# A change to a kernel

A Trainium2 kernel in raw Bass. Each change is traced through the code before it is run; then its result is given, and at the end why.

## The inputs

From the reference program:

~~~python
D_MODEL = 1024
BATCH = 1
SEQ = 512
DEPTH = 1
CHUNK = 64
Q_BLOCK = 128
PLE_DIM = 256
EPS = 1e-6
NEG_INF = -1e30
MLA_HEADS = 8
MLA_Q_RANK = 256
MLA_KV_RANK = 128
MLA_NOPE = 64
MLA_ROPE = 32
MLA_QK = MLA_NOPE + MLA_ROPE
MLA_V = 64
ROPE_THETA = 10000.0
DIFF_HEADS = 4
DIFF_QK = 64
DIFF_V = 2 * DIFF_QK
MIX_WIDTH = MLA_HEADS * MLA_V + DIFF_HEADS * DIFF_V
NUM_BUCKETS = 32
MAX_DISTANCE = 1024
D_FF = 2816
CONV_WIDTH = 3
OFF_Q_LAT = 0
OFF_KV_LAT = OFF_Q_LAT + MLA_Q_RANK
OFF_K_ROPE = OFF_KV_LAT + MLA_KV_RANK
OFF_DIFF_Q = OFF_K_ROPE + MLA_ROPE
OFF_DIFF_K = OFF_DIFF_Q + DIFF_HEADS * 2 * DIFF_QK
OFF_DIFF_V = OFF_DIFF_K + DIFF_HEADS * 2 * DIFF_QK
IN_COLS = OFF_DIFF_V + DIFF_HEADS * DIFF_V
ATT_HEADS = 8
ATT_HEAD_DIM = 128
KV_LATENT = 256
IDX_HEADS = 8
IDX_DIM = 64
TOPK_MAX = 256
ATT_SCALE = ATT_HEAD_DIM ** -0.5
INDEX_SCALE = (IDX_HEADS ** -0.5) * (IDX_DIM ** -0.5)
DN_HEADS = 8
DN_DK = 128
DN_DV = 128
CONV_WIDTH_2 = 4
N_GROUPS = 4
EXPERT_TOPK = 2
def setup_inputs(seed=0):
    out = dict(first_inputs(seed))
    for name, value in second_inputs(seed + 1).items():
        if name != "x":
            out[name + "_2"] = value
    return out
def setup_inputs(seed=0):
    import zlib
    import numpy as np
    out = dict(_drawn_inputs(seed))
    spreads = {}
    factors = {'q_lat_norm_g': 4.518,
     'kv_lat_norm_g': 3.022,
     'mla_q_norm_g': 3.865,
     'mla_k_norm_g': 3.995,
     'lambda_q2': 7.09,
     'conv_b': 4.727,
     'ple_norm_g': 2.765,
     'b_ada_2': 3.912,
     'kv_norm_g_2': 22.82,
     'dn_norm_g_2': 22.091}
    for name, (base, spread) in spreads.items():
        noise = np.random.default_rng([zlib.crc32(name.encode()), seed]).standard_normal(out[name].shape)
        drawn = base * np.exp(spread * noise) if base else spread * noise
        out[name] = jnp.asarray(drawn.astype(out[name].dtype))
    for name, factor in factors.items():
        out[name] = (out[name] * factor).astype(out[name].dtype)
    return out
~~~

## The kernel

This version passes the check below. Parts that the changes do not touch are left out, as marked.

~~~python
import math
from collections import Counter
from contextlib import ExitStack
import numpy as np
import concourse.bass as bass
from concourse import mybir
ALU = mybir.AluOpType
ACT = mybir.ActivationFunctionType
AX = mybir.AxisListType
F32 = mybir.dt.float32
I32 = mybir.dt.int32
P = 128
SEQ, D = 512, 1024
# ... lines 14 to 18 left out
DIFF_H, DIFF_QK, DIFF_V = 4, 64, 128
# ... lines 20 to 43 left out
BIG = -3e38
# ... lines 45 to 59 left out
CONSTS, N_CONST = layout([
# ... lines 61 to 63 left out
    ("cos", NT * 16), ("sin", NT * 16), ("chunk_mask", 512), ("causal_mask", 512),
# ... lines 65 to 73 left out
def shape_constants():
# ... lines 75 to 86 left out
    put("chunk_mask", diag)
# ... lines 88 to 112 left out
def build(nc, t, out):
    SC1 = [nc.dram_tensor("relative_bias_lines", (P, DIFF_H, 640), F32, kind="Internal").ap(),
# ... lines 115 to 117 left out
    with ExitStack() as ctx:
        def sem(name):
            return ctx.enter_context(nc.semaphore(name))
# ... lines 121 to 145 left out
        def const(name, *dims):
            a, n = CONSTS[name]
            v = cst[:, a:a + n]
            return v.rearrange("p (a b) -> p a b", a=dims[0]) if dims else v
# ... lines 150 to 155 left out
        ident = const("ident")
# ... lines 157 to 163 left out
        stat8 = tiny(16)
        neg_max = tiny(8)
# ... lines 166 to 168 left out
        eps_col, ln_eps_col = tiny(1), tiny(1)
# ... lines 170 to 200 left out
        diff_bias = S1["kT"].rearrange("p a b -> p (a b)")[:, 0:4 * 512].rearrange("p (a b) -> p a b", a=4)
        diff_o = S1["v"]
        diff_s = [S1["s"][:, j, :] for j in range(4)] + [S1["lat"].rearrange("p a b -> p (a b)")[:, j * SEQ:(j + 1) * SEQ]
# ... lines 204 to 217 left out
        S4 = areas([("yT", (8, SEQ)), ("dnT", (8, SEQ)), ("q", (HG, SEQ)), ("k", (HG, SEQ)), ("v", (HG, SEQ)),
                    ("z", (NT, HG * DH))]
                   + [(n, (HG, P)) for n in ("tmp", "decay", "A", "AT", "qk", "qkT", "k_tail", "k_bg", "v_b",
                                             "X", "XT", "L0", "L1", "u", "wT", "state")]
# ... lines 222 to 240 left out
        yb = place(CONSTS["chunk_mask"][0], 2, D)
# ... lines 242 to 266 left out
        wide = flat_T[:, 928:928 + NT * 32].rearrange("p (a b) -> p a b", a=NT)
        picked = flat_T[:, 1152:1152 + 2 * NT * 32].rearrange("p (j a b) -> p j a b", j=2, a=NT)
        over_by = flat_T[:, 1408:1408 + EXPERTS * NT].rearrange("p (a b) -> p a b", a=EXPERTS)
        selected = flat_T[:, 1536:1536 + NT * 32].rearrange("p (a b) -> p a b", a=NT)
        slot_past = flat_T[:, 1088:1088 + BLOCKS]
        slot_hot = xg.rearrange("p (a b) -> p a b", a=2 * NT)
        pairs_of = place(M0 + 3 * D, EXPERTS, EXPERTS)
        assert BLOCKS == EXPERTS
        ints = ctx.enter_context(nc.sbuf_tensor("ints", [P, 3 * BLOCKS + SPARE + 1], I32))
        slot_token = ints[:, 0:BLOCKS]
        order_i = ints[:, BLOCKS:2 * BLOCKS + SPARE]
        slot_to = ints[:, 2 * BLOCKS + SPARE:3 * BLOCKS + SPARE]
        spare_i = ints[:, 3 * BLOCKS + SPARE:3 * BLOCKS + SPARE + 1]
        banks = [ctx.enter_context(nc.psum_tensor(f"bank{i}", [P, 512], F32)) for i in range(8)]
        dve_full, dve_free = sem("dve_ring_full"), sem("dve_ring_free")
        act_full, act_free = sem("act_ring_full"), sem("act_ring_free")
        loaded = sem("inputs_loaded")
        x_loaded = sem("x_loaded")
        p_loaded = sem("p_loaded")
        ln_loaded = sem("ln_rows_loaded")
        ln2_loaded = sem("ln_rows_2_loaded")
        route_loaded = sem("route_weights_loaded")
        w_full = [sem(f"weights_in_slot{i}") for i in range(SLOTS)]
        w_free = sem("weights_used_early")
        dve_step, act_step, pool_step = sem("dve_step"), sem("act_step"), sem("pool_step")
        var_ready, std_ready = sem("variance_ready"), sem("deviation_ready")
        tp_ready = sem("rows_to_transpose_ready")
        s_ready, e_ready, p_ready = sem("scores_masked"), sem("scores_exp"), sem("probabilities_ready")
        silu_in, silu_out = sem("conv_ready"), sem("silu_ready")
        sig_out, sig_used = sem("gates_ready"), sem("gates_used")
        to_act, from_act = sem("dve_to_act"), sem("act_to_dve")
        to_pe = sem("dve_to_pe")
        to_pool, from_pool = sem("dve_to_pool"), sem("pool_to_pe")
        line_out, bias_in = sem("bias_line_written"), sem("bias_loaded")
        x_spilled = sem("x_rows_written")
        expand_loaded = sem("expansion_weights_loaded")
        items = []
        def w3(ap):
            return ap.rearrange("(k p) n -> p k n", p=P)
        def item(name, *loads):
            items.append((name, loads))
        def slot_view(n, k, width, extra=0):
            return place(ring + (n % SLOTS) * SLOT + extra, k, width)
        def add(name, src, k, width):
            n = len(items)
            item(name, (slot_view(n, k, width), w3(src)))
        W = {k: v[0] if len(v.shape) > 2 or k.startswith("w_") else v for k, v in t.items()}
        for name, a, b in (("lat", 0, LAT), ("dq", LAT, LAT + 512), ("dk", LAT + 512, LAT + 1024),
                           ("dv", LAT + 1024, LAT + 1536)):
            add(name, W["w_in"][:, a:b], KD, b - a)
        for c in range(12):
            add("ada", W["w_ada_2"][:, c * 512:(c + 1) * 512], KD, 512)
        for c in range(2):
            add("out", W["w_out"][:, c * 512:(c + 1) * 512], KD, 512)
# ... lines 321 to 363 left out
        mark = {}
        units = [(h, q) for h in range(8) for q in range(NT)]
        diff_units = [(h, q) for h in range(DIFF_H) for q in range(NT)]
# ... lines 367 to 399 left out
        xt_full, xt_taken, x_scaled = sem("x_turned"), sem("x_turned_taken"), sem("x_scaled")
        x_gathered = sem("x_gathered")
        x_back, x_grown = sem("x_rows_read_back"), sem("x_rows_times_alpha")
        mod_written, mod_back = sem("modulation_written"), sem("modulation_by_row")
        place_full = [sem(f"expert_weights_in_place{i}") for i in range(PLACES)]
        gate_full, up_full, silu_done, hb_ready = (sem(n) for n in ("gate_full", "up_full", "silu_done", "hidden"))
        ht_full, ht_taken, y_full = sem("hidden_turned"), sem("hidden_turned_taken"), sem("y_full")
        y0_taken, y1_taken = sem("y_left_taken"), sem("y_right_taken")
        y_stored = [sem(f"y_stored{i}") for i in range(2)]
        y_back = [sem(f"y_gathered{q}") for q in range(NT)]
        x_done, out_stored = sem("x_done"), sem("out_stored")
        tables_ready, experts_known = sem("tables_ready"), sem("experts_known")
        slots_known = sem("slots_known")
# ... lines 413 to 441 left out
        def _(pe):
            done = Counter()
            nxt = Counter()
            def bank(ring_name):
                n = done[ring_name]
# ... lines 447 to 450 left out
            def full(last, ring_name):
                done[ring_name] += 1
                last.then_inc(dve_full if ring_name == "dve" else act_full, 1)
            def taken(ring_name):
                pe.wait_ge(dve_free if ring_name == "dve" else act_free, done[ring_name])
# ... lines 456 to 461 left out
            def used(ring_name=None):
                item_done.append((dve_full, done["dve"]) if ring_name == "dve" else (act_full, done["act"]))
# ... lines 464 to 500 left out
            def biases():
                to_wait(to_pe)
                for h in range(DIFF_H):
# ... lines 504 to 508 left out
            def modulation_sums(c):
# ... lines 510 to 516 left out
                mark["ada", c] = done["act"]
            def modulation(c):
                pe.wait_ge(act_free, mark["ada", c])
# ... lines 520 to 541 left out
            def head_turns(G, width):
# ... lines 543 to 549 left out
                mark["heads", u] = done["act"]
            def expand(q):
                lq = [latT[:, k, q * P:(q + 1) * P] for k in range(3)]
                b = bank("dve")
                full(product(b[:, :], [(lq[k], wq[:, k, 0:512]) for k in range(2)]), "dve")
                b = bank("dve")
                full(product(b[:, 0:256], [(lq[k], wq[:, k, 512:768]) for k in range(2)]), "dve")
                for a in range(2):
                    b = bank("dve")
                    full(product(b[:, :], [(lq[2], wkv[:, 0, a * 512:(a + 1) * 512])]), "dve")
            expand(0)
            for q in range(NT):
                modulation_sums(2 * q)
                head_turns(8, QK)
                modulation(2 * q)
                modulation_sums(2 * q + 1)
                if q < NT - 1:
                    expand(q + 1)
                head_turns(8, QK)
                modulation(2 * q + 1)
            taken("act")
            def attention(name, qT, kT, K, v_of, out_of, pT):
                nbuf = pT.shape[1]
                def scores(n):
                    h, q = units[n]
                    b = bank("dve")
                    full(product(b[:, 0:(q + 1) * P], [(qT[0:K, h, q * P:(q + 1) * P],
                                                        kT[0:K, h, 0:(q + 1) * P])]), "dve")
                def turns(n):
                    h, q = units[n]
                    to_wait(p_ready)
                    src = sbuf[:, n % 3, :]
                    turn("act", [src[:, k * P:(k + 1) * P] for k in range(q + 1)])
                    mark[name, "T", n] = done["act"]
                def values(h):
                    b = bank("dve")
                    pe.wait_ge(act_free, mark[name, "T", 4 * h + 3])
                    o = out_of(b, h)
                    for k in range(NT):
                        last = pe.matmul(o[:, k * P:SEQ], v_of(k, h), pT[:, h % nbuf, k, k * P:SEQ],
                                         start=(k == 0), stop=(k == NT - 1))
                    full(last, "dve")
                    mark[name, "PV", h] = done["dve"]
                sbuf = (S1 if name == "mla" else S3)["s"]
                N = len(units)
                scores(0)
                scores(1)
                for n in range(N + 1):
                    if n + 2 < N:
                        scores(n + 2)
                    if name == "mla" and n % 4 == 0 and n // 4 < 4:
                        modulation_sums(8 + n // 4)
                    if name == "mla" and n % 4 == 2 and n // 4 < 4:
                        modulation(8 + n // 4)
                    if n >= 1 and units[n - 1][1] == NT - 1:
                        values(units[n - 1][0])
                    if n < N:
                        turns(n)
                taken("dve")
            attention("mla", hT, S1["kT"], QK,
                      lambda k, h: S1["v"][:, k, h * 64:(h + 1) * 64],
                      lambda b, h: b[64 * (h % 2):64 * (h % 2) + 64, :], S1["pT"])
            for q in range(NT):
                head_turns2 = head_turns
                for _ in range(2):
                    to_wait(tp_ready)
                    u = nxt["unit"]
                    nxt["unit"] += 1
                    turn("act", [heads[:, u % 2, a * P:(a + 1) * P] for a in range(4)])
                    mark["heads", u] = done["act"]
            taken("act")
            def diff_scores(n):
                if n >= len(diff_units):
                    return
                h, q = diff_units[n]
                for m in range(2):
                    b = bank("dve")
                    full(product(b[:, 0:(q + 1) * P], [(hT[64 * m:64 * m + 64, h, q * P:(q + 1) * P],
                                                        hT[64 * m:64 * m + 64, 4 + h, 0:(q + 1) * P])]), "dve")
            def diff_turns(n):
                h, q = diff_units[n]
                to_wait(p_ready)
                turn("act", [diff_s[2 * (n % 3)][:, k * P:(k + 1) * P] for k in range(q + 1)])
                mark["diff", "T", n] = done["act"]
            def diff_values(n):
                h, q = diff_units[n]
                b = bank("dve")
                pe.wait_ge(act_free, mark["diff", "T", n])
                full(product(b[:, 0:P], [(S1["pT"][:, n % 2, k, 0:P], S1["dv"][:, k, h * P:(h + 1) * P])
                                         for k in range(q + 1)]), "dve")
                mark["diff", "PV", n] = done["dve"]
            diff_scores(0)
            diff_scores(1)
            diff_scores(2)
# ... lines 644 to 652 stand in the diff
            taken("act")
            for c in range(2):
                by_token("dve", weights("out")[0], S1["yT"], 512)
                used("dve")
            mark["attention added"] = done["dve"]
            xnb = S2["xn"]
            turn_x(True)
            for a, n in ff_chunks:
                for name in ("gate", "up"):
                    by_feature("dve", weights(name)[0], hT, n // P)
                    used("dve")
            taken("dve")
            for c in range(2):
                open_banks = []
                for i, (k0, nk) in enumerate(down_parts):
                    w = weights("down")[0]
                    for q in range(NT):
                        if i == 0:
                            n = done["dve"] + q
                            pe.wait_ge(dve_free, n - 3)
                            open_banks.append(banks[n % 4])
                        for k in range(nk):
                            last = pe.matmul(open_banks[q][:, :], S2["act"][:, k0 + k, q * P:(q + 1) * P],
                                             w[:, k, :], start=(i == 0 and k == 0),
# ... lines 677 to 683 left out
                done["dve"] += 4
# ... lines 685 to 703 left out
            item_done[at_item] = (dve_full, done["dve"])
# ... lines 705 to 721 left out
            for q in range(NT):
                last = pe.matmul(b[:, q * 8:(q + 1) * 8], const("upper"), gdec[:, q, :], start=True, stop=True)
# ... lines 724 to 752 left out
            for g in range(2):
                for part in range(3):
                    w = weights("qkv")[0]
                    for i in range(4):
# ... lines 757 to 760 left out
                        if part:
                            to_wait(to_pe)
                            b = bank("act")
                            full(product(b[:, :], [(const("ones"), flat(S4[("tmp", "decay")[i % 2]]))]), "act")
# ... lines 765 to 779 left out
                for ch in range(NT):
                    cs = slice(ch * P, (ch + 1) * P)
                    if ch == 0:
                        to_wait(to_pe)
                        four("dve", lambda h: B["tmp"][:, h, :], lambda h: const("upper"))
# ... lines 785 to 790 left out
                    mark["AT", g, ch] = done["act"]
                    to_wait(to_pe)
                    for lv in range(6):
                        to_wait(from_pool)
                        turned_at = []
                        for half in HALVES:
                            if lv:
                                pe.wait_ge(dve_free, updated[half[0]])
                                turn("act", [B["X"][:, h, :] for h in half])
                            some("act", half, lambda h: B[f"L{lv % 2}"][:, h, :], lambda h: B["X"][:, h, :])
                            turned_at.append(done["act"])
                        mark["T", g, ch, lv] = done["act"]
# ... lines 803 to 805 left out
                        for half, at_ in zip(HALVES, turned_at):
# ... lines 807 to 811 left out
                            updated[half[0]] = done["dve"]
                        if lv == 2 and ch < NT - 1:
                            to_wait(to_pe)
                            four("dve", lambda h: B["tmp"][:, h, :], lambda h: const("upper"))
# ... lines 816 to 829 left out
            for c in range(2):
# ... lines 831 to 833 left out
                mark["branch", 2 * c] = done["dve"]
# ... lines 835 to 838 left out
                mark["branch", 2 * c + 1] = done["dve"]
# ... lines 840 to 848 left out
            def normal_rows_turned(q):
                to_wait(to_pe)
                mark["x normalised", q] = nxt[to_pe]
                for hf in range(2):
                    turn("dve", [x[:, q, (4 * hf + k) * P:(4 * hf + k + 1) * P] for k in range(4)])
                turned_at[q] = done["dve"]
# ... lines 855 to 872 left out
            mark["x normalised"] = nxt[to_pe]
            routed_rows(3)
            mark["routed"] = done["dve"]
            b = bank("dve")
            to_wait(to_pe)
            pe.matmul(b[:, 0:(NT + 1) * 32], const("upper_strict"), flat(both_and_none), start=True, stop=False)
            for r in range(NT):
                later = b[:, 32 * (r + 1):32 * (NT + 1)].rearrange("p (a b) -> p a b", b=32)
                last = pe.matmul(later, const("ones"), both[:, r:r + 1, :].to_broadcast([P, NT - r, 32]),
# ... lines 882 to 941 left out
        def _(dve):
            n_of = Counter()
            def V(ins, signal=None):
                signal = dve_step if signal is None else signal
                ins.then_inc(signal, 1)
                n_of[signal] += 1
                dve.wait_ge(signal, n_of[signal])
            def take():
                n = n_of["taken"]
                n_of["taken"] += 1
                dve.wait_ge(dve_full, n + 1)
                return banks[n % 4]
            def wait_next(s, n=1):
                n_of["w", s] += n
                dve.wait_ge(s, n_of["w", s])
            tt, ts, stt = dve.tensor_tensor, dve.tensor_scalar, dve.scalar_tensor_tensor
            def inner(v, n):
                return v[:, :, None].to_broadcast([P, v.shape[1], n])
            def over(v, g):
                return v[:, None, :].to_broadcast([P, g, v.shape[1]])
# ... lines 962 to 966 left out
            def norm_heads(dst, src, G, width, gain, sq, signal=None):
                sq = sq[:, 0:G * width].rearrange("p (g d) -> p g d", g=G)
                V(tt(sq, src, src, ALU.mult))
                V(dve.tensor_reduce(stat8[:, 0:G], sq, AX.X, ALU.add))
                scale_var(stat8[:, 0:G], width, EPS, var_ready)
                invert(stat8[:, 0:G])
                V(tt(dst, src, inner(stat8[:, 0:G], width), ALU.mult))
                V(tt(dst, dst, over(gain, G), ALU.mult), signal)
# ... lines 975 to 996 left out
            V(dve.memset(eps_col, EPS))
# ... lines 998 to 1004 left out
            def modulation(c):
                b = take()
                if c in (4, 5, 10, 11):
                    o = gate_rows[:, c // 10, (c % 2) * 512:(c % 2) * 512 + 512]
                    V(stt(o, b[:, :], 1.0, o, ALU.add, ALU.add), dve_free)
                else:
                    j = {0: 0, 1: 1, 3: 2, 4: 3}[c // 2]
                    V(stt(mod[:, j, (c % 2) * 4:(c % 2) * 4 + 4], b[:, 0:4], float(j % 2),
# ... lines 1013 to 1015 left out
            V(dve.tensor_copy(rel_wide[0:BUCKETS, :, :],
                              rel_table[0:BUCKETS, :, None].to_broadcast([BUCKETS, DIFF_H, P])), to_pe)
            for h in range(DIFF_H):
# ... lines 1019 to 1021 left out
            V(dve.tensor_reduce(first_of_32, ident.rearrange("p (a b) -> p b a", b=32)[:, 0, :], AX.X, ALU.add))
            V(dve.tensor_copy(cond_b, inner(cond, 32)), to_pe)
            V(ts(a_neg, a_neg, -1.0, None, ALU.mult))
            V(tt(lam[:, 2:3], lam[:, 0:1], lam[:, 1:2], ALU.subtract))
# ... lines 1026 to 1028 left out
            for a, w, o in ((0, Q_RANK, 0), (Q_RANK, KV_RANK, 4)):
                sq = square[:, 0:NT * w].rearrange("p (g d) -> p g d", g=NT)
                V(tt(sq, lat[:, :, a:a + w], lat[:, :, a:a + w], ALU.mult))
                V(dve.tensor_reduce(stat8[:, o:o + 4], sq, AX.X, ALU.add))
                scale_var(stat8[:, o:o + 4], w, EPS, var_ready if o else None)
            invert(stat8[:, 0:8])
            V(tt(lat[:, :, 0:Q_RANK], lat[:, :, 0:Q_RANK], inner(stat8[:, 0:4], Q_RANK), ALU.mult))
            V(tt(lat[:, :, Q_RANK:384], lat[:, :, Q_RANK:384], inner(stat8[:, 4:8], KV_RANK), ALU.mult), to_pe)
# ... lines 1037 to 1041 left out
            def rope(v, q, signal):
                c = over(const("cos", NT)[:, q, :], 8)
                s = over(const("sin", NT)[:, q, :], 8)
# ... lines 1045 to 1050 left out
                V(tt(t1, r[0], r[1], ALU.subtract))
                V(tt(t2, r[2], r[3], ALU.add), signal)
            def heads_free(u):
                if u >= 2 and ("heads", u - 2) in mark:
                    dve.wait_ge(act_full, mark["heads", u - 2])
            for q in range(NT):
# ... lines 1057 to 1059 left out
                V(dve.tensor_copy(v[:, 0:512], take()[:, :]), dve_free)
                V(dve.tensor_copy(v[:, 512:768], take()[:, 0:256]), dve_free)
                v = v.rearrange("p (g d) -> p g d", g=8)
                norm_heads(v, v, 8, QK, rows("mla_q_norm_g"), square)
                rope(v, q, tp_ready)
                heads_free(u + 1)
                v = heads[:, 1, :].rearrange("p (g d) -> p g d", g=8)
                for a in range(2):
                    b4 = take()[:, :].rearrange("p (a b) -> p a b", a=4)
                    V(dve.tensor_copy(v[:, 4 * a:4 * a + 4, 0:64], b4[:, :, 0:64]))
                    V(dve.tensor_copy(S1["v"][:, q, 256 * a:256 * a + 256].rearrange("p (a b) -> p a b", a=4),
                                      b4[:, :, 64:128]), dve_free)
                if q:
                    modulation(2 * q - 1)
                modulation(2 * q)
                V(dve.tensor_copy(v[:, :, 64:96], over(lat[:, q, 384:416], 8)))
                norm_heads(v, v, 8, QK, rows("mla_k_norm_g"), square)
                rope(v, q, tp_ready)
            modulation(2 * NT - 1)
            def attention(name, s, scale, bias_of, put):
                def score(n):
                    h, q = units[n]
                    w = (q + 1) * P
# ... lines 1083 to 1090 stand in the diff
                    r = row_sum[:, n % 4:n % 4 + 1]
                    V(dve.reciprocal(r, r))
                    V(ts(s[:, n % 3, 0:w], s[:, n % 3, 0:w], r, None, ALU.mult), p_ready)
                N = len(units)
                score(0)
                for n in range(N + 1):
                    if n + 1 < N:
                        score(n + 1)
                    if name == "mla" and n % 4 == 3 and n // 4 < 4:
                        modulation(8 + n // 4)
                    if n < N:
                        share(n)
                    if n >= 5 and (n - 5) % 4 == 0:
                        put(take(), (n - 5) // 4)
                put(take(), 7)
            def put_mla(b, h):
                o = slice(64 * (h % 2), 64 * (h % 2) + 64)
                V(dve.tensor_copy(S1["yT"][o, h // 2, :], b[o, :]), dve_free)
            attention("mla", S1["s"], QK ** -0.5, lambda q: const("chunk_mask")[:, 384 - q * P:512], put_mla)
            for q in range(NT):
                for j, (src, g) in enumerate(((S1["dq"], "diff_q_norm_g"), (S1["dk"], "diff_k_norm_g"))):
                    u = 8 + 2 * q + j
                    heads_free(u)
# ... lines 1114 to 1120 stand in the diff
                w = (q + 1) * P
                if n >= 3:
# ... lines 1123 to 1131 stand in the diff
            diff_score(0)
            diff_score(1)
            for n, (h, q) in enumerate(diff_units):
                if n + 2 < len(diff_units):
                    diff_score(n + 2)
                w, j = (q + 1) * P, 2 * (n % 3)
                wait_next(e_ready, 2)
                V(dve.reciprocal(row_sum[:, j:j + 2], row_sum[:, j:j + 2]))
                s0, s1 = diff_s[j][:, 0:w], diff_s[j + 1][:, 0:w]
                V(ts(s1, s1, row_sum[:, j + 1:j + 2], lam[:, 2:3], ALU.mult, ALU.mult))
                V(stt(s0, s0, row_sum[:, j:j + 1], s1, ALU.mult, ALU.subtract), p_ready)
                if n >= 1:
                    diff_out(n - 1)
            diff_out(len(diff_units) - 1)
            for q in range(NT):
                v = diff_o[:, q, :].rearrange("p (g d) -> p g d", g=4)
                norm_heads(v, v, 4, P, rows("diff_out_norm_g"), square, tp_ready)
            def add_to_x():
                for c in range(2):
                    for q in range(NT):
                        o = x[:, q, c * 512:(c + 1) * 512]
                        V(tt(o, o, take()[:, :], ALU.add), dve_free)
            add_to_x()
            norm_x(S2["xn"], flat(S2["conv"]), column("ffn_norm_g"))
            def conv(b, dst, taps_, w_col, bias, signal):
# ... lines 1157 to 1160 left out
                for back in range(1, taps_):
                    o = dst[:, back:SEQ]
                    V(stt(o, b[:, 0:SEQ - back], w_col(taps_ - 1 - back), o, ALU.mult, ALU.add),
                      signal if back == taps_ - 1 else None)
                V(dve.tensor_copy(stat8[:, 14:15], eps_col), dve_free)
# ... lines 1166 to 1195 left out
            V(dve.tensor_reduce(stat[:, 0:NT], sq, AX.X, ALU.add))
# ... lines 1197 to 1201 left out
            V(tt(u, sm[:, :, 328:336], over(rows("dt_bias_2"), NT), ALU.add))
# ... lines 1203 to 1205 left out
            V(stt(gdec, u, 0.0, au, ALU.max, ALU.add))
            V(tt(gdec, gdec, over(a_neg, NT), ALU.mult), to_pe)
# ... lines 1208 to 1215 left out
            for q in (1, 2, 3):
# ... lines 1217 to 1223 left out
                V(tt(sc, sc, const("causal_mask")[:, 384 - q * P:512], ALU.add))
                for _ in range(TOPK // 8):
                    V(dve.max(top8, sc))
                    V(dve.match_replace(sc, top8, sc, BIG))
                V(ts(S3["sel"][:, q - 1, 0:w], sc, BIG / 2, NEG, ALU.is_gt, ALU.mult))
            def put_dsa(b, h):
                V(dve.tensor_copy(S3["qT"][:, h, :], b[:, :]), dve_free)
            attention("dsa", S3["s"], DH ** -0.5,
                      lambda q: const("causal_mask")[:, 384 - q * P:512] if q == 0
                      else S3["sel"][:, q - 1, 0:(q + 1) * P], put_dsa)
            B = S4
            for g in range(2):
                gh = slice(g * HG, g * HG + HG)
                def result_norm(g, ch, step):
                    if step == 0:
                        V(tt(result_sq, result, result, ALU.mult))
                    if step == 1:
                        V(dve.tensor_reduce(stat8[:, 0:HG], result_sq, AX.X, ALU.add))
                        scale_var(stat8[:, 0:HG], P, EPS, var_ready)
                    if step == 2:
                        invert(stat8[:, 0:HG])
                    if step == 3:
                        V(tt(result, result, inner(stat8[:, 0:HG], P), ALU.mult))
                    if step == 4:
                        V(tt(result, result, over(rows("dn_norm_g_2"), HG), ALU.mult))
# ... lines 1249 to 1251 left out
                for part, name in enumerate("qkv"):
                    for i in range(4):
# ... lines 1254 to 1261 left out
                        if part:
                            wait_next(from_act)
                            V(dve.reciprocal(sq, sq))
                            V(stt(before, before, DH ** -0.5 if part == 1 else 1.0, sq, ALU.mult, ALU.mult))
                def decays_spread(ch):
                    V(dve.tensor_copy(B["tmp"], inner(gdec[:, ch, gh], P)), to_pe)
                def decays_differ(ch):
                    b = take()[:, :].rearrange("p (a b) -> p a b", a=HG)
                    V(tt(B["decay"], inner(gsum[:, ch, gh], P), b, ALU.subtract))
                    V(dve.tensor_copy(g_last[ch % 2], b[:, :, P - 1]), dve_free)
                def decays_bound(ch):
                    V(tt(tail, g_last[ch % 2], gsum[:, ch, gh], ALU.subtract))
                    V(ts(B["decay"], B["decay"], 0.0, None, ALU.min), to_act)
                def decays_end():
                    wait_next(from_act)
                    V(tt(B["decay"], B["decay"], over(const("lower"), HG), ALU.mult))
# ... lines 1278 to 1282 left out
                for ch in range(NT):
# ... lines 1284 to 1286 left out
                    V(tt(B["X"], B["A"], over(const("level0"), HG), ALU.mult))
                    V(tt(B["X"], over(ident, HG), B["X"], ALU.subtract))
                    dve.wait_ge(act_free, mark["AT", g, ch])
                    V(tt(B["XT"], B["AT"], over(const("level0_t"), HG), ALU.mult))
                    V(tt(B["XT"], over(ident, HG), B["XT"], ALU.subtract), to_pe)
                    b = take()[:, :].rearrange("p (a b) -> p a b", a=HG)
                    V(tt(B["qk"], b, B["decay"], ALU.mult))
                    V(dve.tensor_copy(stat8[:, 14:15], eps_col), dve_free)
                    V(dve.tensor_copy(stat8[:, 14:15], eps_col), to_pe)
# ... lines 1296 to 1300 left out
                    for lv in range(6):
                        for half in HALVES:
                            b = take()[:, 0:2 * P].rearrange("p (a b) -> p a b", a=2)
                            o = B["X" if lv < 5 else "XT"][:, half[0]:half[-1] + 1, :]
                            V(tt(o, o, b, ALU.subtract), dve_free)
# ... lines 1306 to 1316 left out
                    V(tt(B["v_b"], B["u"], b, ALU.subtract), dve_free)
# ... lines 1318 to 1345 left out
            def out2_added(q):
                for c in range(2):
                    o = x[:, q, c * 512:(c + 1) * 512]
                    V(tt(S5["tmp"], take()[:, :], gate_rows[:, 0, c * 512:(c + 1) * 512], ALU.mult), dve_free)
                    V(stt(o, o, ALPHA, S5["tmp"], ALU.mult, ALU.add), var_ready if c else None)
# ... lines 1351 to 1354 left out
            V(ts(rev, const("iota")[:, 0:8], -1.0, 16.0, ALU.mult, ALU.add))
            for j in range(2):
                V(ts(token_key[:, j * NT:(j + 1) * NT], const("token"), float(j * SEQ - EMPTY), None, ALU.add))
# ... lines 1358 to 1374 left out
            def first_max(hot_, v, m, width):
                V(dve.tensor_reduce(m, v, AX.X, ALU.max))
                V(tt(hot_, v, inner(m, width), ALU.is_equal))
                V(tt(hot_, hot_, over(rev[:, 0:width], NT), ALU.mult))
                V(dve.tensor_reduce(r_t, hot_, AX.X, ALU.max))
# ... lines 1380 to 1384 left out
            V(dve.tensor_reduce(e_in, selected.rearrange("p q (g e) -> p q e g", g=GROUPS), AX.X, ALU.add))
            first_max(hot[0], e_in, r_m1, 8)
            V(stt(e_in, hot[0], -1e30, e_in, ALU.mult, ALU.add))
# ... lines 1388 to 1394 left out
            V(stt(key, n_of_e, 32.0, const("key_bias"), ALU.mult, ALU.add))
            V(tt(pairs_of, over(key, EXPERTS), inner(key, EXPERTS), ALU.is_gt))
            V(dve.tensor_reduce(place_of, pairs_of, AX.X, ALU.add))
            V(ts(past, place_of, float(SINGLES), float(HALF), ALU.min, ALU.mult))
            V(stt(row_of, place_of, float(HALF), past, ALU.mult, ALU.add))
            V(ts(past, place_of, float(SINGLES), -float(HALF), ALU.is_ge, ALU.mult))
            V(ts(past, past, float(P), None, ALU.add))
            V(tt(jump, n_of_e, past, ALU.subtract))
            V(tt(over_by, inner(jump, NT), over(const("block_start")[:, 0:NT], EXPERTS), ALU.is_gt))
            V(dve.tensor_reduce(spare_n, over_by, AX.X, ALU.add))
            V(dve.tensor_tensor_scan(spare_end, const("ones")[:, 0:32], spare_n, 0.0, ALU.mult, ALU.add))
            V(tt(jump, spare_end, spare_n, ALU.subtract))
            V(stt(jump, jump, float(P), row_of, ALU.mult, ALU.subtract))
            V(stt(jump, jump, float(MAIN * P), past, ALU.add, ALU.subtract))
            V(tt(wide, rank, over(past, NT), ALU.is_ge))
            V(tt(wide, wide, over(jump, NT), ALU.mult))
            V(tt(wide, wide, rank, ALU.add))
            V(tt(wide, wide, over(row_of, NT), ALU.add))
            V(tt(picked, choice_all, wide[:, None, :, :].to_broadcast([P, 2, NT, 32]), ALU.mult))
            V(dve.tensor_reduce(dest_all, picked.rearrange("p j a b -> p (j a) b"), AX.X, ALU.add))
            N2 = 2 * NT
            V(tt(ge, over(const("block_start"), N2), inner(dest_all, BLOCKS + 1), ALU.is_le))
            V(dve.tensor_reduce(count, ge[:, :, 1:BLOCKS + 1], AX.X, ALU.add))
            V(tt(in_block, ge[:, :, 0:BLOCKS], ge[:, :, 1:BLOCKS + 1], ALU.subtract))
            V(tt(in_block, in_block, inner(token_key, BLOCKS), ALU.mult))
            V(stt(place_in, count, -float(P), dest_all, ALU.mult, ALU.add))
            V(tt(slot_hot, over(const("iota"), N2), inner(place_in, P), ALU.is_equal), to_pe)
            V(tt(pairs_of, over(place_of, EXPERTS), inner(const("iota")[:, 0:EXPERTS], EXPERTS), ALU.is_equal))
            V(tt(pairs_of, pairs_of, over(const("iota")[:, 0:EXPERTS], EXPERTS), ALU.mult))
            b = take()[:, 0:BLOCKS]
            V(ts(slot_past, b, float(SEQ - EMPTY), -float(SEQ), ALU.is_ge, ALU.mult))
            V(stt(slot_token, b, float(EMPTY), slot_past, ALU.add, ALU.add), slots_known)
            V(ts(slot_to, b, float(EMPTY), None, ALU.add), dve_free)
            V(dve.tensor_reduce(order_f[:, 0:EXPERTS], pairs_of, AX.X, ALU.add))
            o = pairs_of[:, 0:SPARE, :]
            V(tt(o, over(spare_end, SPARE), inner(const("iota")[:, 0:SPARE], EXPERTS), ALU.is_le))
            V(dve.tensor_reduce(order_f[:, EXPERTS:EXPERTS + SPARE], o, AX.X, ALU.add))
            V(ts(order_i, order_f, float(EXPERTS - 1), None, ALU.min), experts_known)
            V(dve.tensor_copy(spare_i, spare_end[:, EXPERTS - 1:EXPERTS]), tables_ready)
            V(tt(e_tmp[:, :, 0:4], logit[:, :, 0:4], inner(r_g, 4), ALU.subtract), to_act)
            V(tt(r_m2, r_m2, r_m1, ALU.subtract), to_act)
            def gates():
                wait_next(from_act)
                V(dve.tensor_reduce(r_g, e_tmp[:, :, 0:4], AX.X, ALU.add))
# ... lines 1439 to 1475 left out
            for q in range(NT):
                dve.wait_ge(x_grown, q + 1)
                dve.wait_ge(y_back[q], 16)
                V(stt(tail_y, y_of[:, 2 * q, :], gate_of[0][:, q:q + 1], x[:, q, :], ALU.mult, ALU.add))
                V(stt(x[:, q, :], y_of[:, 2 * q + 1, :], gate_of[1][:, q:q + 1], tail_y, ALU.mult, ALU.add), var_ready)
# ... lines 1481 to 1484 left out
        def _(act):
# ... lines 1486 to 1491 left out
            def take():
                n = n_of["taken"]
                n_of["taken"] += 1
                act.wait_ge(act_full, n + 1)
                return banks[4 + n % 4]
            def wait_next(s, n=1):
                n_of["w", s] += n
                act.wait_ge(s, n_of["w", s])
# ... lines 1500 to 1502 left out
            def spread_of(q, junk):
                wait_next(var_ready)
                mean, dev = stat[:, q:q + 1], stat[:, 4 + q:5 + q]
                C(act.activation(junk, x[:, q, :], ACT.Copy, scale=-1.0 / D, accum_out=mean))
                C(act.activation(junk, x[:, q, :], ACT.Square, bias=mean, accum_out=dev))
                C(act.activation(dev, dev, ACT.Sqrt, bias=ln_eps_col, scale=1.0 / D), std_ready)
            def copy_out(dst, src):
                C(act.activation(dst, src, ACT.Copy), act_free)
            act.wait_ge(loaded, 16 * n_loads)
            wait_next(to_act)
            C(act.activation(lam[:, 0:2], lam[:, 0:2], ACT.Exp))
            C(act.activation(a_neg, rows("a_log_2"), ACT.Exp))
            act.wait_ge(dve_free, 3)
            C(act.activation(cond, column("c_2"), ACT.Silu), from_act)
            root(stat[:, 0:NT])
            for name, w in (("lat", LAT), ("dq", 512), ("dk", 512), ("dv", 512)):
                for q in range(NT):
                    copy_out(S1[name][:, q, :], take()[:, 0:w])
            root(stat8[:, 0:8])
            def modulation_part(c):
                copy_out(ada_part[:, c % 2, :], take()[:, :])
            for q in range(NT):
                for j, dst in enumerate((hT, S1["kT"])):
                    modulation_part(2 * q + j)
                    root(stat8[:, 0:8])
                    for a in range(2):
                        copy_out(dst[0:QK, 4 * a:4 * a + 4, q * P:(q + 1) * P],
                                 take()[0:QK, :].rearrange("p (a b) -> p a b", a=4))
            def attention(name, s, pT):
                nbuf = pT.shape[1]
                def exp(n):
                    w = (units[n][1] + 1) * P
                    wait_next(s_ready)
                    v = s[:, n % 3, 0:w]
                    C(act.activation(v, v, ACT.Exp, bias=neg_max[:, n % 4:n % 4 + 1], scale=-1.0,
                                     accum_out=row_sum[:, n % 4:n % 4 + 1]), e_ready)
                def turned(n):
                    h, q = units[n]
                    if h >= nbuf and q == 0:
                        act.wait_ge(dve_full, mark[name, "PV", h - nbuf])
                    copy_out(pT[:, h % nbuf, 0:q + 1, q * P:(q + 1) * P],
                             take()[:, 0:(q + 1) * P].rearrange("p (a b) -> p a b", a=q + 1))
                N = len(units)
                for n in range(N + 1):
                    if n < N:
                        exp(n)
                    if n >= 1:
                        turned(n - 1)
                    if name == "mla" and n % 4 == 0 and n // 4 < 4:
                        modulation_part(8 + n // 4)
            attention("mla", S1["s"], S1["pT"])
            for q in range(NT):
                for j in range(2):
                    root(stat8[:, 0:8])
                    copy_out(hT[:, 4 * j:4 * j + 4, q * P:(q + 1) * P],
                             take()[:, :].rearrange("p (a b) -> p a b", a=4))
            for n in range(len(diff_units) + 1):
                if n < len(diff_units):
                    w = (diff_units[n][1] + 1) * P
                    for m in range(2):
                        j = 2 * (n % 3) + m
                        wait_next(s_ready)
                        v = diff_s[j][:, 0:w]
                        C(act.activation(v, v, ACT.Exp, bias=neg_max[:, j:j + 1], scale=-1.0,
                                         accum_out=row_sum[:, j:j + 1]), e_ready)
                if n >= 1:
                    q = diff_units[n - 1][1]
                    if n >= 3:
                        act.wait_ge(dve_full, mark["diff", "PV", n - 3])
                    copy_out(S1["pT"][:, (n - 1) % 2, 0:q + 1, 0:P],
                             take()[:, 0:(q + 1) * P].rearrange("p (a b) -> p a b", a=q + 1))
            for q in range(NT):
                root(stat8[:, 0:4])
                copy_out(S1["yT"][:, 4:8, q * P:(q + 1) * P], take()[:, :].rearrange("p (a b) -> p a b", a=4))
            root(stat[:, 0:NT])
            for m in range(FT):
                wait_next(silu_in)
                C(act.activation(S2["act"][:, m, :], S2["conv"][:, m % 2, :], ACT.Silu), silu_out)
            root(stat[:, 0:NT])
            for i in range(8):
                if i >= 2:
                    act.wait_ge(sig_used, i - 1)
                C(act.activation(S2["sig"][:, i % 2, :], take()[:, :], ACT.Sigmoid), act_free)
                C(act.activation(stat8[:, 15:16], eps_col, ACT.Copy), sig_out)
            copy_out(S3["k_idx"], take()[:, :])
            for m in range(4):
                copy_out(S3["q_idx"][:, m, :], take()[:, :])
            root(stat[:, 0:NT])
            wait_next(to_act)
# ... lines 1592 to 1594 left out
            C(act.activation(au, au, ACT.Exp, scale=-1.0))
            C(act.activation(au, au, ACT.Ln, bias=const("ones")[:, 0:1]), from_act)
# ... lines 1597 to 1607 left out
            for g in range(2):
                for part, name in enumerate("qkv"):
                    for i in range(4):
                        if part:
                            C(act.activation(flat(B[("tmp", "decay")[i % 2]]), take()[:, :], ACT.Sqrt,
                                             bias=eps_col), act_free)
                            C(act.activation(stat8[:, 15:16], eps_col, ACT.Copy), from_act)
# ... lines 1615 to 1628 left out
                for ch in range(NT):
                    four_out(B["AT"])
                    for lv in range(6):
# ... lines 1632 to 1637 left out
                        if lv == 1 and ch:
                            root(stat8[:, 0:HG])
# ... lines 1640 to 1645 left out
                root(stat8[:, 0:HG])
                result_out(NT - 1)
            for c in range(2):
                for part in range(2):
                    for m in range(4):
                        j = 2 * c + part
                        if j:
                            act.wait_ge(dve_free, mark["branch", j - 1] - 3 + m)
                        C(act.activation(S5["sig"][:, m, :], take()[:, :], ACT.Sigmoid), act_free)
                        C(act.activation(stat8[:, 15:16], eps_col, ACT.Copy), sig_out)
# ... lines 1656 to 1661 left out
            def expert_block(n):
# ... lines 1663 to 1667 left out
                if n == MAIN - 1:
                    act.wait_ge(x_back, 16)
                    for q in range(NT):
                        C(act.activation(x[:, q, :], x[:, q, :], ACT.Copy, scale=2.0 ** 0.25), x_grown)
# ... lines 1672 to 1680 left out
        def _(pool):
            n_of = Counter()
            pool.wait_ge(dve_free, 3 + 2 * NT + 2 * DIFF_H)
            pool.dma_start(bias_line, bias_head).then_inc(line_out, 16)
            pool.wait_ge(line_out, 16)
            pool.wait_ge(dve_full, mark["mla", "PV", 7])
            for h in range(DIFF_H):
                src = bass.AP(tensor=bias_line.tensor, offset=h * 640 + 127,
                              ap=[[DIFF_H * 640 - 1, P], [1, 512]])
                pool.dma_start(diff_bias[:, h, :], src).then_inc(bias_in, 16)
            pool.wait_ge(dve_free, mark["attention added"])
# ... lines 1692 to 1696 left out
            for g in range(2):
                for ch in range(NT):
                    pool.wait_ge(act_free, mark["AT", g, ch])
                    for lv in range(6):
                        if lv >= 2:
                            pool.wait_ge(act_full, mark["T", g, ch, lv - 2])
                        mask = const("levels_t", 6)[:, lv, :][:, None, :].to_broadcast([P, HG, P])
                        pool.tensor_tensor(S4[f"L{lv % 2}"], S4["AT"], mask, ALU.mult).then_inc(from_pool, 1)
            pool.wait_ge(dve_full, mark["branch", 0])
# ... lines 1706 to 1711 left out
            for q in range(NT):
                pool.wait_ge(to_pe, mark["x normalised", q])
# ... lines 1714 to 1751 left out
        def _(sp):
# ... lines 1753 to 1764 left out
            place_free = [(dve_full, mark["branch", 0]), (dve_full, mark["branch", 2]), (dve_full, mark["branch", 3]),
                          item_done[len(items) - 3], item_done[len(items) - 2], (x_spilled, 16 * NT),
                          (to_pe, mark["x normalised"]), (to_pe, mark["x normalised"]), (dve_full, mark["routed"]),
                          item_done[len(items) - 1]]
            def load(i):
                at_ = place_of_load[i]
                if load_after[i] is None:
                    sp.wait_ge(*place_free[at_])
                    if PLACE_AT[at_] == work - NT * D:
                        sp.wait_ge(dve_full, mark["routed"])
# ... lines 1775 to 1827 left out
~~~

## The check

Each version is built for the chip and then run in the instruction-level simulator with its race detector on. The run must end, and the outputs must be finite and agree with the reference within bounds. A version can fail by a data race, a semaphore race, a deadlock, NaN or inf, wrong values, a read of memory that it has not written, or a refusal by the build. The simulator fills memory that was never written with NaN and refuses most reads of bytes that still belong to an earlier tile.

## Change 1, to the kernel above

~~~diff
--- before.py
+++ after.py
@@ -644,9 +644,9 @@
             for n in range(17):
                 if n >= 1:
                     diff_values(n - 1)
+                diff_scores(n + 3)
                 if n < 16:
                     diff_turns(n)
-                diff_scores(n + 3)
             for q in range(NT):
                 to_wait(tp_ready)
                 turn("act", [diff_o[:, q, h * P:(h + 1) * P] for h in range(4)])
@@ -1083,8 +1083,9 @@
                     if n >= 3:
                         dve.wait_ge(act_full, mark[name, "T", n - 3])
                     b = take()
-                    V(stt(s[:, n % 3, 0:w], b[:, 0:w], -scale, bias_of(q), ALU.mult, ALU.subtract), dve_free)
-                    V(dve.tensor_reduce(neg_max[:, n % 4:n % 4 + 1], s[:, n % 3, 0:w], AX.X, ALU.min), s_ready)
+                    V(dve.tensor_tensor_reduce(s[:, n % 3, 0:w], b[:, 0:w], bias_of(q), -scale, -BIG, ALU.add, ALU.min,
+                                               neg_max[:, n % 4:n % 4 + 1]), dve_free)
+                    V(dve.tensor_copy(stat8[:, 14:15], eps_col), s_ready)
                 def share(n):
                     w = (units[n][1] + 1) * P
                     wait_next(e_ready)
@@ -1114,7 +1115,7 @@
                     norm_heads(heads[:, j, 0:512].rearrange("p (g d) -> p g d", g=8),
                                src[:, q, :].rearrange("p (g d) -> p g d", g=8), 8, 64, rows(g), square, tp_ready)
             dve.wait_ge(bias_in, 16 * DIFF_H)
-            V(tt(diff_bias, diff_bias, over(const("chunk_mask"), DIFF_H), ALU.add))
+            V(stt(diff_bias, diff_bias, DIFF_QK ** 0.5, over(const("chunk_mask"), DIFF_H), ALU.mult, ALU.add))
             s = S1["s"]
             def diff_score(n):
                 h, q = diff_units[n]
@@ -1123,9 +1124,9 @@
                     dve.wait_ge(act_full, mark["diff", "T", n - 3])
                 for m in range(2):
                     j = 2 * (n % 3) + m
-                    V(stt(diff_s[j][:, 0:w], take()[:, 0:w], -DIFF_QK ** -0.5, diff_bias[:, h, 384 - q * P:512],
-                          ALU.mult, ALU.subtract), dve_free)
-                    V(dve.tensor_reduce(neg_max[:, j:j + 1], diff_s[j][:, 0:w], AX.X, ALU.min), s_ready)
+                    V(dve.tensor_tensor_reduce(diff_s[j][:, 0:w], take()[:, 0:w], diff_bias[:, h, 384 - q * P:512],
+                                               -DIFF_QK ** -0.5, -BIG, ALU.add, ALU.min, neg_max[:, j:j + 1]), dve_free)
+                V(dve.tensor_copy(stat8[:, 14:15], eps_col), s_ready)
             def diff_out(n):
                 h, q = diff_units[n]
                 V(dve.tensor_copy(diff_o[:, q, h * P:(h + 1) * P], take()[:, 0:P]), dve_free)
~~~

### Trace

1. The diff, hunk by hunk.
 a. PE, diff loop: `diff_scores(n + 3)` moves ahead of `diff_turns(n)`. Touched: the dve bank ring (banks 0-3) and the act ring.
 b. DVE `score(n)` in `attention` (mla and dsa): the `stt` and the `tensor_reduce` become one `tensor_tensor_reduce` that signals `dve_free`, with accumulator `neg_max[:, n % 4:n % 4 + 1]`. A copy into `stat8[:, 14:15]` then signals `s_ready`.
 c. `diff_bias` becomes `diff_bias * DIFF_QK ** 0.5 + chunk_mask`.
 d. DVE `diff_score(n)`: the same fusion, inside `for m in range(2)`. The `stat8` copy that signals `s_ready` stands at the indentation of the `for`, not of its body.

2. Hunk a, bank ring. Can PE now wait for a bank that DVE frees only after `p_ready`? Number the dve banks from the first diff score. `diff_scores(0..2)` take 0-5. Trip 0 takes 6,7 for unit 3. Trip 1 takes 8 for `diff_values(0)` and 9,10 for unit 4. In general trip n takes 3n+5, then 3n+6 and 3n+7. The last needs bank 3n+3 released, which is m=0 of unit n+2. DVE runs `diff_score(n + 2)` at its own trip n before its `p_ready` for n. That call needs the scores of unit n+2 and `mark["diff", "T", n - 1]`, which PE issued on trip n-1. For trip 0, banks 6,7 need banks 2,3, released by `diff_score(1)`. At trip 13, `diff_scores(16)` returns at once. No cycle comes from this move.

3. Hunk a, take order. On the dve ring PE produces S0 S1 S2 S3 V0 S4 V1 and so on. DVE takes score 0, 1, 2, then 3, `diff_out(0)`, 4, `diff_out(1)`. These match. The act ring holds only the turns in this loop, and their order is unchanged.

4. Hunk b, values. The old result is `-scale*b - bias`; the new one is `(b + bias) * -scale`, taking the arguments as scale, then initial value, then the two ops. The bias is therefore multiplied by `scale`: 96^-0.5 = 0.102 for mla, 128^-0.5 = 0.088 for dsa. In both calls the bias is only a mask (`chunk_mask`, `causal_mask`, `sel`), so a large negative entry stays large if `NEG` has the reference's 1e30 size. The line that sets `NEG` is left out. The initial value `-BIG` is 3e38, neutral for a min.

5. Hunk b, operands and order. One input is PSUM (`b`) and the other SBUF, so only one tensor comes from PSUM, as the Trainium skill's PSUM page requires of VectorE. That `tensor_tensor_reduce` accepts these ops is not shown by any printed line. The Vector page states that an op with an accumulator output is two instructions, the main one and an accumulator read. Could ACT read `neg_max` too early? `s_ready` is now raised by the later copy. The same page says a held instruction starts only when every earlier Vector instruction has finished, and here `V` also waits on `dve_free` before that copy. Whether the increment covers the accumulator read is not stated for this call; `conv` follows its own last op with the same kind of trailing copy.

6. Hunk b, counts. mla `score(n)` raises `s_ready` once, and ACT `exp(n)` does one `wait_next(s_ready)`. 32 units give 32 against 32. `dve_free` still rises once per `take()`, so Pool's `3 + 2 * NT + 2 * DIFF_H` and all bank counts hold. The copy writes column 14 of `stat8`; ACT's roots use columns 0:8 and 0:4, and its own dummy writes are in column 15.

7. Hunk c. With DIFF_QK = 64 the factor is 8. The score becomes `(b + 8*bias + mask) * -1/8 = -b/8 - bias - mask/8`. The true bias comes back exactly and only the mask shrinks by eight. `dve.wait_ge(bias_in, 16 * DIFF_H)` stands before it, so the loads have landed.

8. Hunk d, semaphore counts. The producer before: for each m, `tensor_reduce(...)` with `s_ready`, two per unit. The producer now: one `V(dve.tensor_copy(stat8[:, 14:15], eps_col), s_ready)` after the m loop, one per unit. The consumer on ACT is unchanged:
 `for m in range(2): j = 2 * (n % 3) + m; wait_next(s_ready)`, with `n_of["w", s] += n`, so two counts per unit. Let B be the value after mla on both sides (32).

9. Does the shortfall stop anything, given that DVE scores ahead? By hand:
 - `diff_score(0)`, `diff_score(1)`: `s_ready` = B+2.
 - DVE trip 0: `diff_score(2)` gives B+3, then `wait_next(e_ready, 2)`.
 - ACT unit 0: waits B+1 and B+2, both met; `e_ready` rises by 2. DVE passes and raises `p_ready`; PE turns unit 0.
 - DVE trip 1: `diff_score(3)` needs `mark["diff", "T", 0]`, available; `s_ready` = B+4. ACT unit 1 waits B+3 and B+4, both met; `e_ready` total +4.
 - DVE trip 2: `diff_score(4)` gives B+5, then it waits for `e_ready` +6.
 - ACT unit 2: m=0 waits B+5, met, `e_ready` +5. m=1 waits B+6.
 B+6 is raised only by `diff_score(5)`, at DVE trip 3. DVE stands in trip 2 waiting for `e_ready` +6, which only the blocked m=1 exponential gives.

10. Could another instruction raise `s_ready`? The printed raisers are `score(n)` and `diff_score(n)` only, both on DVE and in program order; the next `score` is in dsa, behind this point. Over the whole phase there are 16 increments against 32 waits. PE meanwhile waits in `to_wait(p_ready)` for unit 2.

11. Does a race appear before the stop? ACT waits for more than it needs: unit 0 m=0 reads after B+1, which comes after both halves of unit 0; unit 2 m=0 reads after B+5. Slot 0 is rewritten by `diff_score(3)` after `e_ready` +2 and after `T` 0. Neither access is unordered, and the count waited for has one writer.

12. Weighing. Fixed on every schedule: ACT waits for `s_ready` B+6 while DVE waits for `e_ready` +6, at diff unit 2. Hunks a and c hold; hunk b leaves small doubt over the legality of the fused instruction and the unseen `NEG`. The forecast is a deadlock in the differential attention, with a build refusal as the lesser alternative.

Verdict before the run: it deadlocks (chance of passing: 2 in 100).

### Result

The version deadlocked.

~~~text
DeadlockException: Deadlock detected!
simulate(): machine quiescent with 26 timeline(s) still parked — deadlock:
  Core 0: DVE waits for ACT, ACT waits for DVE.
  The program has branches, so an instruction said to be still to come may never run.
  Core 0: DVE is stuck at I-7873 (Reciprocal, kernel.py:1140): scores_exp (Sem121) is 37 and must be >= 38. ACT I-12096 (Activation, kernel.py:15
~~~

## Trying a fix

Steps 8 and 9 found it: `scores_exp` is `e_ready`, and 37 against 38 is step 9's B+5 against B+6 with B = 32; the message is cut in ACT's part. ACT must take one `s_ready` per unit, which keeps the change's single signal. The printed `score`/`exp` pair already matches.

~~~diff
--- before.py
+++ after.py
@@ -1561,7 +1561,7 @@
                 if n < len(diff_units):
                     w = (diff_units[n][1] + 1) * P
+                    wait_next(s_ready)
                     for m in range(2):
                         j = 2 * (n % 3) + m
-                        wait_next(s_ready)
                         v = diff_s[j][:, 0:w]
                         C(act.activation(v, v, ACT.Exp, bias=neg_max[:, j:j + 1], scale=-1.0,
~~~

Now 16 waits meet 16 increments, and unit n's one wait covers both halves, since the copy follows both fused operations. `e_ready` still rises twice per unit, and the dsa counts start equal at 48 on both sides. The first 32 units ran through the fused instruction, so a build refusal is out. The left-out value of `NEG`, which decides the scaled masks, and the new score order after unit 2 remain a small risk. Chance of passing: 90 in 100.

The patched version passed the check.

The run confirms the count: with one wait per unit the check passes, on a version that was not run on a chip. The patch cures the fault and keeps every hunk of the change. It keeps the change's coarser signal: the first exponential of a unit still waits until both of its halves are scored, an overlap that the version before the change allowed. The printed lines show no other place to mend. The message's 37 and 38 are counts of `e_ready`, 32 from mla plus step 9's +5 and +6; step 9's B+5 and B+6 are counts of `s_ready`, which happens to start from the same 32.

## Why change 1 failed

The rule comes from the code: a counting wait needs as many increments as its consumer consumes. Before the change each half's `tensor_reduce` raised `s_ready` inside `for m in range(2)`, matching ACT's wait for each m. The single copy after the loop left half of those waits unfed. A chip would hang too: the two waits have no other source of increments.

The trace in hindsight. The forecast was right, and steps 8 and 9 decided it. The bank numbers of step 2, the 16 against 32 of step 10 and the scaling in steps 4 and 7 recount correctly. One sentence of step 10 is false: PE does not wait in `to_wait(p_ready)` for unit 2. ACT copies out the turn of unit 1 only after both exponentials of unit 2, so PE stops earlier in trip 2, in `diff_values(1)`, at `pe.wait_ge(act_free, mark["diff", "T", n])`. The cycle between DVE and ACT is unaffected.

Step 4 leaned on the left-out `NEG` line and on an assumed argument order, and step 5 left the fused op's legality open. The patched version keeps both fused ops and passes the build and the comparison, so the check accepts their form, their values and the scaled masks. When the accumulator read lands on a chip relative to the increment was not run.

To carry over. When a per-item signal is moved to a separate instruction, check its indentation against the loop and count increments against the consumer's waits per trip. Carry the count past any work-ahead, which here hid the shortfall until the third unit.
